# A change to a kernel

A Trainium2 kernel in raw Bass. Each change is traced through the code before it is run; then its result is given, and at the end why.

## The inputs

From the reference program:

~~~python
D_MODEL = 1024
BATCH = 1
SEQ = 512
DEPTH = 2
N_MIXERS = 2
N_Q_HEADS = 16
N_KV_HEADS = 2
HEAD_DIM = 64
QKV_DIM = (N_Q_HEADS + 2 * N_KV_HEADS) * HEAD_DIM
WINDOW = 128
ATTN_BLOCK = 128
N_REL_BUCKETS = 32
REL_MAX_DISTANCE = 128
CONV_DIM = D_MODEL
CONV_WIDTH = 3
N_GROUPS = 4
EXPERTS_PER_GROUP = 8
N_EXPERTS = N_GROUPS * EXPERTS_PER_GROUP
TOP_K_IN_GROUP = 2
EXPERT_FF = 512
MOE_BLOCK = 128
RMS_EPS = 1e-5
N_ATTN_LAYERS = (DEPTH + 1) // 2
N_CONV_LAYERS = DEPTH // 2
kernel_name = "hybrid_swa_shortconv_hmoe"
_drawn_inputs = setup_inputs
def setup_inputs(seed: int = 0) -> dict:
    key = jax.random.key(seed)
    ks = jax.random.split(key, 24)
    f32 = jnp.float32
    nrm = lambda k, shape, s: (jax.random.normal(k, shape, f32) * s)
    D = D_MODEL
    return {
        "x": nrm(ks[0], (BATCH, SEQ, D), 1.0),
        "norm_mix": 1.0 + nrm(ks[1], (DEPTH, D), 0.02),
        "norm_ffn": 1.0 + nrm(ks[2], (DEPTH, D), 0.02),
        "final_norm": 1.0 + nrm(ks[3], (D,), 0.02),
        "rel_bias": nrm(ks[4], (N_REL_BUCKETS, N_Q_HEADS), 0.5),
        "attn_w_qkv": nrm(ks[5], (N_ATTN_LAYERS, D, QKV_DIM), D ** -0.5),
        "attn_b_qkv": nrm(ks[6], (N_ATTN_LAYERS, QKV_DIM), 0.02),
        "attn_w_o": nrm(ks[7], (N_ATTN_LAYERS, N_Q_HEADS * HEAD_DIM, D), (N_Q_HEADS * HEAD_DIM) ** -0.5),
        "attn_b_o": nrm(ks[8], (N_ATTN_LAYERS, D), 0.02),
        "attn_sinks": nrm(ks[9], (N_ATTN_LAYERS, N_Q_HEADS), 1.0),
        "conv_w_in": nrm(ks[10], (N_CONV_LAYERS, D, 3 * CONV_DIM), D ** -0.5),
        "conv_w": nrm(ks[11], (N_CONV_LAYERS, CONV_WIDTH, CONV_DIM), CONV_WIDTH ** -0.5),
        "conv_w_out": nrm(ks[12], (N_CONV_LAYERS, CONV_DIM, D), CONV_DIM ** -0.5),
        "moe_w_group": nrm(ks[13], (DEPTH, D, N_GROUPS), D ** -0.5),
        "moe_b_group": nrm(ks[14], (DEPTH, N_GROUPS), 0.01),
        "moe_w_expert": nrm(ks[15], (DEPTH, D, N_EXPERTS), D ** -0.5),
        "moe_b_expert": nrm(ks[16], (DEPTH, N_EXPERTS), 0.01),
        "moe_w_gate_up": nrm(ks[17], (DEPTH, N_EXPERTS, D, 2 * EXPERT_FF), D ** -0.5),
        "moe_w_down": nrm(ks[18], (DEPTH, N_EXPERTS, EXPERT_FF, D), EXPERT_FF ** -0.5),
    }
def setup_inputs(seed=0):
    import zlib
    import numpy as np
    out = dict(_drawn_inputs(seed))
    spreads = {}
    factors = {}
    for name, (base, spread) in spreads.items():
        noise = np.random.default_rng([zlib.crc32(name.encode()), seed]).standard_normal(out[name].shape)
        drawn = base * np.exp(spread * noise) if base else spread * noise
        out[name] = __import__('jax').numpy.asarray(drawn.astype(out[name].dtype))
    for name, factor in factors.items():
        out[name] = (out[name] * factor).astype(out[name].dtype)
    return out
~~~

## The kernel

This version passes the check below. Parts that the changes do not touch are left out, as marked.

~~~python
from contextlib import ExitStack
import concourse.bass as bass
from concourse import mybir
P = 128
F32R = mybir.dt.float32r
F32 = mybir.dt.float32
I32 = mybir.dt.int32
U32 = mybir.dt.uint32
ALU = mybir.AluOpType
ACT = mybir.ActivationFunctionType
X = mybir.AxisListType.X
BLOCK = 64
BIG_SLOTS = 2
SMALL_SLOTS = 2
RMS_EPS = 1e-5
MASKED = -1e30
PAD = -3e38
WINDOW = 128
BUCKETS = 32
ARENA = 13328
MAX_DIST = 128
def bucket_bounds():
    import math
    import numpy as np
    exact = BUCKETS // 2
    d = np.arange(WINDOW)
    far = exact + (np.log(np.maximum(d, exact).astype(np.float32) / exact) / math.log(MAX_DIST / exact)
                   * (BUCKETS - exact)).astype(np.int32)
    b = np.where(d < exact, d, np.minimum(far, BUCKETS - 1))
    return [(k, int(d[b == k].min()), int(d[b == k].max())) for k in range(BUCKETS) if (b == k).any()]
def build_trunk(nc, x, norm_mix, norm_ffn, final_norm, rel_bias, w_qkv, b_qkv, w_o, b_o, sinks,
                w_in, conv_w, w_out, w_group, b_group, w_expert, b_expert, w_gate_up, w_down, out):
    _, T, D = x.shape
    TT, DT = T // P, D // P
    L, E = w_gate_up.shape[0], w_gate_up.shape[1]
    FF = w_down.shape[2]
    FT = FF // P
    NG = w_group.shape[2]
    EG = E // NG
    H = sinks.shape[1]
    HD = 64
    KV = (w_qkv.shape[2] - H * HD) // (2 * HD)
    HG = H // KV
    GP = 8
    NR = GP + E
    ROUNDS = T // BLOCK
    HALF = D // 2
    PAIRS = E // 2
    LAST_CUTS = 4
    NONE = 2 * T
    with ExitStack() as ctx:
        def sb(name, shape, dt=F32):
            return ctx.enter_context(nc.sbuf_tensor(name, shape, dt))
        def sem(name):
            return ctx.enter_context(nc.semaphore(name))
# ... lines 56 to 61 left out
        with ExitStack() as first:
            plain = {k: first.enter_context(nc.sbuf_tensor(k, shape, F32)) for k, shape in shared.items()}
        rounded = {k: sb(k + "_parts", shape, F32R) for k, shape in shared.items()}
        big, small, xr, xt, arena = (plain[k] for k in shared)
        h = sb("h", [P, TT, D])
        gain = sb("gain", [P, D])
        ident = sb("ident", [P, P])
        upper = sb("upper", [P, P])
        ones = sb("ones", [P, P])
# ... lines 71 to 84 left out
        ps = [ctx.enter_context(nc.psum_tensor(f"ps{i}", [P, 512], F32)) for i in range(8)]
        toeplitz = nc.dram_tensor("toeplitz", [H, 3 * P], F32, kind="Internal").ap()
        rows_dram = [nc.dram_tensor(f"rows{l}", [2 * NONE, HALF], F32, kind="Internal").ap() for l in range(L)]
        class Carve:
            def __init__(self, at=0):
                self.at = at
            def __call__(self, *shape):
                n = 1
                for s in shape:
                    n *= s
                a = arena[:, self.at:self.at + n]
                self.at += n
                assert self.at <= ARENA, self.at
                if len(shape) == 1:
                    return a
                names = "abcd"[:len(shape)]
                return a.rearrange(f"p ({' '.join(names)}) -> p {' '.join(names)}",
                                   **{k: s for k, s in zip(names[1:], shape[1:])})
# ... lines 103 to 124 left out
        def backwards(a):
            *lead, (step, n) = [list(x) for x in a.ap]
            return bass.AP(tensor=a.tensor, offset=a.offset + (n - 1) * step, ap=[*lead, [-step, n]])
        def parts(a):
            return bass.AP(tensor=rounded[a.tensor.name], offset=a.offset, ap=[list(x) for x in a.ap])
# ... lines 130 to 141 left out
        rt = cut(TT, 256)
        xg = cut(DT, 2 * BLOCK)
        silu = cut(2, FF)
# ... lines 145 to 147 left out
        x_high = cut(TT, D)
        y_rows = cut(2, HALF)
        dcol = cut(TT, 2)
        where_f = cut(2)
        where = cut(2).bitcast(I32)
        picked = rt.rearrange("p t c -> p (t c)")
        hid = gain[:].rearrange("p (j f) -> p j f", j=2)
        early = xt[:].rearrange("p (a k b) c -> p a k (b c)", a=2, k=2)
        stage = [early[:, 0], early[:, 1], late[:, 0], late[:, 1]]
        assert L == 2 and T == 512 and D == 1024 and HG == 8 and KV == 2
        x_in = [sem(f"x_in{t}") for t in range(TT)]
        rows_done = sem("rows_done")
        consts_ready = sem("consts_ready")
# ... lines 161 to 245 left out
        over = [Stage(f"o{l}") for l in range(L)]
        round_ready = [sem(f"round_ready{l}") for l in range(L)]
        over_in = [sem(f"over_in{l}") for l in range(L)]
        QUARTERS = 4
        QC = D // QUARTERS
        BIG_EXPERT = [2, 2 + E + QUARTERS + 1]
        BIG_CONV = 2 + E
        def big_slot(n):
            return n % BIG_SLOTS
        def big_loaded(eng, n, more=0):
            own = sum(big_slot(m) == big_slot(n) for m in range(BIG_CONV - 1, BIG_CONV + QUARTERS + 1) if m < n)
            eng.wait_ge(big_in[big_slot(n)], 16 * (n // BIG_SLOTS + 1 - own) + 16 * more)
        def down_slot(odd, j):
            return (late.rearrange("p a b c -> p (a b) c"), xt[:].rearrange("p (a b) c -> p a (b c)", a=FT))[j] \
                if odd else small[:, j]
        def down_loaded(eng, l, i, odd, j):
            eng.wait_ge(down_in[odd][j], 16 * (i + 1 + l * PAIRS // 2))
        CONV_SPLIT = DT
        KV_W = DT * 2 * KV * HD
        def query_weights(j):
            return big[:, 0, :, j * P:(j + 1) * P], \
                spare[:, KV_W + j % 2 * D:KV_W + (j % 2 + 1) * D].rearrange("p (k n) -> p k n", n=P)
        def queries(n):
            return big[:, 0, n, :].rearrange("p (j c) -> p j c", c=P)
        def key_value_weights():
            return [spare[:, a:a + KV_W].rearrange("p (k n) -> p k n", k=DT) for a in (0, 2 * KV_W)]
        def mix_weights(k):
            return big[:, 1, k, :], spare[:, k * D:(k + 1) * D]
        unit_scores = [scores[:, 0], scores[:, 1], big[:, 0, TT:TT + 2, :].rearrange("p a (b c) -> p (a b) c", c=2 * P)]
        def turned_bank(u, f):
            return ps[(4, 5, 7)[(4 * u + f) % 3]]
        CONV_W = DT * 3 * P
        def conv_weights(j):
            q = j * P // QC
            w = big[:, big_slot(BIG_CONV + q)].rearrange("p a b -> p (a b)")[:, 0:DT * 3 * QC].rearrange(
                "p (a n) -> p a n", n=QC)[:, :, j * P - q * QC:(j + 1) * P - q * QC]
            return w, spare[:, j % 2 * CONV_W:(j % 2 + 1) * CONV_W].rearrange("p (a n) -> p a n", n=P)
        def out_weights(k):
            at = 2 * CONV_W + k * D if k < 2 else (k - 2) * D
            return big[:, big_slot(BIG_CONV + QUARTERS), k, :], spare[:, at:at + D]
        def out_weights_wait(eng, k):
            if k >= 2:
                eng.wait_ge(gates_ps, DT - 1 if k < 5 else DT)
        block = ctx.enter_context(nc.Block())
        @block.sync
        def _(sp):
            def load_big(n, src, dst):
                sp.dma_start(dst, src).then_inc(big_in[big_slot(n)], 16)
            def load_experts_over(l):
                sp.wait_ge(route_ready, l + 1)
                most = sp.value_load(fullest[0:1, 0:1], min_val=0, max_val=T)
                with sp.If(most > BLOCK):
                    with sp.Fori(1, ROUNDS) as r:
                        with sp.If(most > r * BLOCK):
                            with sp.Fori(0, PAIRS) as i:
                                sp.wait_ge(over[l].selected, r * PAIRS + i + (1 - PAIRS))
                                for j in range(2):
                                    e = bass.ds(i * 2 + j, 1)
                                    sp.dma_start(big[:, j], w_gate_up[l, e, :, :].rearrange(
                                        "a (p k) n -> p (a k) n", p=P)).then_inc(over_in[l], 16)
                                    sp.dma_start(small[:, j], w_down[l, e, :, :].rearrange(
                                        "a (p k) n -> p (a k) n", p=P)).then_inc(over_in[l], 16)
                            sp.wait_ge(over[l].down_done, r * E)
                            sp.sem_inc(sp_mark, 1)
                        with sp.Else():
# ... lines 311 to 316 left out
            def load_up(l, es, free):
                for j in range(2):
                    n = BIG_EXPERT[l] + j
                    sp.wait_ge(*free[j])
                    load_big(n, w_gate_up[l, es[j], :, :].rearrange("a (p k) n -> p (a k) n", p=P),
                             big[:, big_slot(n)])
            def load_down(l, es, odd, free):
                for j in range(2):
                    sp.wait_ge(*free[j])
                    sp.dma_start(down_slot(odd, j), w_down[l, es[j], :, :].rearrange("a (p k) n -> p (a k) n", p=P))\
                        .then_inc(down_in[odd][j], 16)
            def load_experts(l, big_free, small_free):
                def experts_of(i):
                    return [bass.ds(i * 2 + j, 1) for j in range(2)]
                def after_up(i):
                    return [(main[l].gu_done, i * 2 - 1 + j) for j in range(2)]
                def after_down(i):
                    return [(main[l].down_done, i * 2 - 3 + j) for j in range(2)]
# ... lines 335 to 350 left out
            def load_rows(l):
                sp.wait_ge(rows_done, l + 1)
                for t in range(TT):
                    sp.dma_start(stage[t], rows_dram[l].rearrange("(k t p c) d -> t p k (c d)", k=2, p=P, c=2)[t])\
                        .then_inc(rows_in[t], 16)
# ... lines 356 to 361 left out
            load_big(0, w_qkv[0, :, 0:H * HD].rearrange("(k p) n -> p k n", p=P), big[:, 0])
            sp.dma_start(bo, b_o[0:1, :].to_broadcast([P, D])).then_inc(bo_in, 16)
            sp.wait_ge(toe_ready, 1)
            sp.dma_start(toeplitz, toe[0:H, :]).then_inc(toe_out, 16)
# ... lines 366 to 373 left out
            sp.dma_start(wr[:, :, GP:NR], w_expert[0].rearrange("(p k) n -> p k n", p=P)).then_inc(router_in[0], 16)
            sp.dma_start(br[:, 0:NG], b_group[0:1, :].to_broadcast([P, NG])).then_inc(router_in[0], 16)
            sp.dma_start(br[:, GP:NR], b_expert[0:1, :].to_broadcast([P, E])).then_inc(router_in[0], 16)
            load_experts(0, [(pT_ps, 4 * TT * KV), (mix_ps, 2 * TT)], [(mix_ps, 2 * TT), (mix_ps, 2 * TT)])
            load_experts_over(0)
# ... lines 379 to 403 left out
        def _(pool):
            nc.gpsimd.memset(eps[:], RMS_EPS).then_inc(eps_ready, 1)
            nc.gpsimd.memset(ident[:], 0.0).then_inc(pool_step, 1)
            nc.gpsimd.memset(ones[:], 1.0).then_inc(pool_step, 1)
            nc.gpsimd.iota(iota[:], [[1, BLOCK]], base=0, channel_multiplier=0,
                           allow_small_or_imprecise_dtypes=True).then_inc(consts_ready, 1)
            nc.gpsimd.iota(base[:], [[-P, TT]], base=NONE, channel_multiplier=-1,
                           allow_small_or_imprecise_dtypes=True).then_inc(consts_ready, 1)
            pool.wait_ge(pool_step, 2)
            nc.gpsimd.affine_select(out=ident[:], in_=ident[:], compare_op=ALU.not_equal, fill=1.0,
# ... lines 414 to 437 left out
            def scatter(S, l, j, i):
                pool.wait_ge(S.row_ready[j], i + 1)
                pool.sem_inc(pool_mark, 1)
                nc.gpsimd.indirect_dma_start(
                    out=rows_dram[l], out_offset=bass.IndirectOffsetOnAxis(ap=where[:, j:j + 1], axis=0),
                    in_=y_rows[:, j, :], in_offset=None,
                    bounds_check=2 * NONE - 1, oob_is_err=False).then_inc(S.scattered[j], 16)
            for l in range(L):
                S = main[l]
# ... lines 447 to 456 left out
                with pool.If(most > BLOCK):
                    with pool.Fori(1, ROUNDS) as r:
                        with pool.If(most > r * BLOCK):
                            with pool.Fori(0, PAIRS) as i:
                                for j in range(2):
                                    scatter(over[l], l, j, r * PAIRS + i - PAIRS)
                                for j in range(2):
                                    pool.wait_ge(over[l].scattered[j], (r * PAIRS + i + (1 - PAIRS)) * 16)
                        with pool.Else():
                            pool.nop()
# ... lines 467 to 474 left out
        def _(act):
            def load_gain(i):
                src = [norm_mix[0:1, :], norm_ffn[0:1, :], norm_mix[1:2, :], norm_ffn[1:2, :],
                       final_norm.rearrange("(a d) -> a d", a=1)][i]
                act.dma_start(gain[:], src.to_broadcast([P, D])).then_inc(gain_in, 16)
            def load_router(l):
                act.dma_start(wr[:, :, 0:NG], w_group[l].rearrange("(p k) n -> p k n", p=P)).then_inc(router_in[l], 16)
                act.dma_start(wr[:, :, GP:NR], w_expert[l].rearrange("(p k) n -> p k n", p=P)).then_inc(router_in[l], 16)
                act.dma_start(br[:, 0:NG], b_group[l:l + 1, :].to_broadcast([P, NG])).then_inc(router_in[l], 16)
                act.dma_start(br[:, GP:NR], b_expert[l:l + 1, :].to_broadcast([P, E])).then_inc(router_in[l], 16)
            def root(i, t):
                if i == 0:
                    act.wait_ge(x_in[t], 16)
                elif i % 2 == 1:
                    act.wait_ge(mix_used, TT * (i - 1) + 2 * t + 2)
                else:
                    act.wait_ge(h_ready, TT * (i // 2 - 1) + t + 1)
                nc.scalar.activation(x_high[:, t] if i % 2 else squares_at, h[:, t, :], ACT.Square,
                                     accum_out=ss[:, t:t + 1]).then_inc(squares, 1)
                act.wait_ge(squares, TT * i + t + 1)
                if i > 0:
                    act.wait_ge(xr_ready, TT * (i - 1) + t + 1)
                nc.scalar.activation(rstd[:, t:t + 1], ss[:, t:t + 1], ACT.Sqrt,
                                     bias=eps[:], scale=1.0 / D).then_inc(root_ready, 1)
            def take_turned(i, t):
                if i in (0, 2):
                    if i == 2 and t == 0:
                        act.wait_ge(h_ready, 2)
                    for half in range(2):
                        act.wait_ge(xt_ps, 8 * i + 2 * t + half + 1)
                        nc.scalar.activation(parts(xt[:, 4 * half:4 * half + 4, t * P:(t + 1) * P]),
                                             ps[(2 * t + half) % 4][:].rearrange("p (a b) -> p a b", b=P), ACT.Copy)\
                            .then_inc(xt_high, 1)
                    return
                act.wait_ge(xt_ps, 8 * i + 2 * t + 1)
                nc.scalar.activation(xt[:, 0:4, t * P:(t + 1) * P],
                                     ps[2 * t % 4][:].rearrange("p (a b) -> p a b", b=P), ACT.Copy).then_inc(xt_even, 1)
                nc.scalar.activation(parts(x_high[:, t]), xr[:, t, :], ACT.Copy).then_inc(x_high_ready, 1)
            def norm(i):
                for t in range(TT):
                    root(i, t)
                    if t >= 1 and i < 4:
                        take_turned(i, t - 1)
                if i < 4:
                    take_turned(i, TT - 1)
                    act.wait_ge(xr_ready, TT * (i + 1))
                if i in (0, 2):
                    load_gain(i + 1)
# ... lines 523 to 526 left out
            def split_high(w, high):
                nc.scalar.activation(parts(high), w, ACT.Copy).then_inc(w_high, 1)
            norm(0)
            big_loaded(act, 0)
# ... lines 531 to 535 left out
            nc.scalar.activation(keys[HD:P, 0, :], keys[0:HD, 0, :], ACT.Copy)
            nc.scalar.activation(keys[0:HD, 1, :], keys[HD:P, 1, :], ACT.Copy).then_inc(keys_ready, 1)
            def att_exp(u):
                b = u % 3
                act.wait_ge(peak_ready, u + 1)
                hi = P if u < KV else 2 * P
                nc.scalar.activation(sink_e[:, b, :], sink_e[:, b, :], ACT.Exp).then_inc(sink_ready, 1)
                for k in range(HG):
                    nc.scalar.activation(unit_scores[b][:, k, 0:hi], unit_scores[b][:, k, 0:hi], ACT.Exp,
                                         bias=peak[:, b, k:k + 1], accum_out=sums[:, b, k:k + 1])\
                        .then_inc(probs_ready, 1)
            def att_scale(u):
                b = u % 3
                hi = P if u < KV else 2 * P
                act.wait_ge(rden_ready, 2 * u + 2)
                for k in range(HG // 2, HG):
                    nc.scalar.activation(unit_scores[b][:, k, 0:hi], unit_scores[b][:, k, 0:hi], ACT.Copy,
                                         scale=rden[:, b, k:k + 1]).then_inc(scaled_act, 1)
            def att_turn(u):
                for f in range(4):
                    act.wait_ge(pT_ps, 4 * u + f + 1)
                    nc.scalar.activation(probsT[:, 2 * f:2 * f + 2],
                                         turned_bank(u, f)[:].rearrange("p (a c q) -> p a c q", a=2, c=2),
                                         ACT.Copy).then_inc(pT_ready, 1)
            def att_take_out(u):
                n, g = u // KV, u % KV
                act.wait_ge(o_ps, u + 1)
                nc.scalar.activation(parts(xt[:, 4 * g:4 * g + 4, n * P:(n + 1) * P]),
                                     ps[6][:].rearrange("p (a b) -> p a b", b=P), ACT.Copy).then_inc(oT_high, 1)
            U = TT * KV
            att_exp(0)
# ... lines 567 to 574 left out
            def router(l):
                act.wait_ge(shift_ready, 2 * l + 1)
                nc.scalar.activation(rt[:, :, 16:20], rt[:, :, 16:20], ACT.Exp).then_inc(exp_ready, 1)
                act.wait_ge(shift_ready, 2 * l + 2)
                nc.scalar.activation(rt[:, :, 20:21], rt[:, :, 20:21], ACT.Exp).then_inc(exp_ready, 1)
            def take_picked(S, i):
                act.wait_ge(S.gathered, i * 2 + 1)
                for half in range(2):
                    ins = nc.scalar.activation(picked[:, half * HALF:(half + 1) * HALF], ps[half][:], ACT.Copy)
                ins.then_inc(S.rows_taken, 1)
            def take(S, i):
                act.wait_ge(S.gathered, i * 2 + 2)
                for half in range(2):
                    ins = nc.scalar.activation(xg[:, 4 * half:4 * half + 4, :],
                                               ps[half][:].rearrange("p (a b) -> p a b", a=4), ACT.Copy)
                ins.then_inc(S.rows_taken, 1)
            def swish(S, n, j):
                act.wait_ge(S.gu_done, n + 1)
                nc.scalar.activation(silu[BLOCK:P, j, :], ps[2 + j][0:BLOCK, :], ACT.Silu).then_inc(S.silu_ready, 1)
            def take_hidden(S, n, j):
                act.wait_ge(S.turned, n + 1)
                nc.scalar.activation(hidT[:, j], ps[4 + j][:, 0:FT * BLOCK].rearrange("p (a b) -> p a b", a=FT),
                                     ACT.Copy).then_inc(S.hidT_ready, 1)
            def pair(S, i, last=False):
                for j in range(2):
                    swish(S, i * 2 + j, j)
                take_hidden(S, i * 2, 0)
                if not last:
                    take_picked(S, i + 1)
                take_hidden(S, i * 2 + 1, 1)
                if not last:
                    take(S, i + 1)
            def experts(l):
                S = main[l]
# ... lines 609 to 633 left out
            def split_conv(j):
                if j * P % QC == 0:
                    q = j * P // QC
                    act.wait_ge(conv_in[q % 2], 16 * 3 * (q // 2 + 1))
                if j >= 2:
                    act.wait_ge(gates_ps, j - 1)
                else:
                    act.wait_ge(rows_done, 1)
                split_high(*conv_weights(j))
            def split_out(ks):
                for k in ks:
                    out_weights_wait(act, k)
                    split_high(*out_weights(k))
# ... lines 647 to 652 left out
            for j in range(DT):
                act.wait_ge(gates_ps, j + 1)
                if j >= 2:
                    act.wait_ge(conv_ready, j - 1)
                nc.scalar.activation(c_gate[:, j % 2, :], ps[3 * (j % 2) + 1][:], ACT.Copy).then_inc(c_ready, 1)
                if j + 2 < DT:
                    split_conv(j + 2)
# ... lines 660 to 670 left out
        def _(pe):
            def turn_tile(i, t):
                pe.wait_ge(xr_ready, TT * i + t + 1)
                for half in range(2):
                    f = 2 * t + half
                    if f >= 4:
                        pe.wait_ge(xt_odd if half else xt_even, TT * i + (f - 4) // 2 + 1)
                    for a in range(4):
                        d = half * 4 + a
                        mm = nc.tensor.transpose(ps[f % 4][:, a * P:(a + 1) * P],
                                                 xr[:, t, d * P:(d + 1) * P], ident[:])
                    mm.then_inc(xt_ps, 1)
                if t == TT - 1:
                    pe.wait_ge(xt_even, TT * (i + 1))
                    pe.wait_ge(xt_odd, TT * (i + 1))
            def turn(i):
                for t in range(TT):
                    turn_tile(i, t)
            def split_product(bank, left, left_low, right, right_low, start, stop):
                for a, b in ((left, right), (left, right_low), (left_low, right)):
                    mm = nc.tensor.matmul(bank, parts(a), parts(b), start=start and a is left and b is right,
                                          stop=stop and a is left_low)
                return mm
# ... lines 694 to 720 left out
            U = TT * KV
# ... lines 722 to 771 left out
            for u in range(U):
# ... lines 773 to 775 left out
                att_out(u)
            def logits(l, t):
                if t == 0:
                    pe.wait_ge(router_in[l], 16 * (4 + (3 if l else 0)))
                pe.wait_ge(xt_even, TT * (2 * l + 1) + t + 1)
                pe.wait_ge(xt_odd, TT * (2 * l + 1) + t + 1)
                for d in range(DT):
                    mm = nc.tensor.matmul(ps[4][:, t * NR:(t + 1) * NR], xt[:, d, t * P:(t + 1) * P], wr[:, d, :],
                                          start=(d == 0), stop=(d == DT - 1))
                mm.then_inc(logits_ps, 1)
            def project(first, i, product):
                for t in range(TT):
                    for ks in ([range(5), range(5, DT)] if t == 0 else [range(DT)]):
                        for half in range(2):
                            f = 2 * t + half
                            if f >= 2:
                                pe.wait_ge(mix_used, first + f - 1)
                            for k in ks:
                                mm = product(ps[6 + f % 2][:], t, half, k)
                            if k == DT - 1:
                                mm.then_inc(mix_ps, 1)
                    if t >= 1:
                        turn_tile(i, t - 1)
                    if t >= 2:
                        logits(i // 2, t - 2)
                logits(i // 2, TT - 2)
                turn_tile(i, TT - 1)
                logits(i // 2, TT - 1)
            def attention_product(bank, t, half, k):
                if t == 0 and half == 0:
                    pe.wait_ge(wo_split, k + 1)
                w, high = mix_weights(k)
                cols = slice(half * HALF, (half + 1) * HALF)
                return split_product(bank, xt[:, k, t * P:(t + 1) * P], xt_low[:, k, t], high[:, cols], w[:, cols],
                                     k == 0, k == DT - 1)
            pe.wait_ge(oT_ready, U)
            project(0, 1, attention_product)
            def router(l):
                pe.wait_ge(mask_ready, l + 1)
                ranks = ps[5][:, 0:TT * E].rearrange("p (t e) -> p t e", e=E)
                nc.tensor.matmul(ranks[:, 0:TT], upper[:], rt[:, :, 224:256], start=True, stop=False)
                for t in range(TT - 1):
                    mm = nc.tensor.matmul(ranks[:, t + 1:TT], ones[:],
                                          rt[:, t:t + 1, 224:256].to_broadcast([P, TT - 1 - t, E]),
                                          start=False, stop=(t == TT - 2))
                mm.then_inc(rank_ps, 1)
                for t in range(TT):
                    mm = nc.tensor.matmul(ps[7][:, 0:E], ones[:], rt[:, t, 224:256], start=(t == 0), stop=(t == TT - 1))
                mm.then_inc(rank_ps, 1)
            def pick(S, i):
                pe.wait_ge(S.selected, i + 1)
                for t in range(TT):
                    for x in (x_high, xr):
                        for half in range(2):
                            mm = nc.tensor.matmul(ps[half][:], parts(sel[:, t].rearrange("p j s -> p (j s)")),
                                                  parts(x[:, t, half * HALF:(half + 1) * HALF]),
                                                  start=(t == 0 and x is x_high), stop=(t == TT - 1 and x is xr))
                mm.then_inc(S.gathered, 1)
            def turn_picked(S, i):
                for t in range(TT):
                    nc.tensor.matmul(ps[4][:, 0:2], parts(sel[:, t].rearrange("p j s -> p (j s)")), parts(dcol[:, t, :]),
                                     start=(t == 0), stop=(t == TT - 1))
                pe.wait_ge(S.rows_taken, i * 2 + 1)
                for d in range(DT):
                    mm = nc.tensor.transpose(ps[d // 4][:, (d % 4) * P:(d % 4 + 1) * P],
                                             picked[:, d * P:(d + 1) * P], ident[:])
                mm.then_inc(S.gathered, 1)
            def gate_up(S, j, w, cuts=None):
                for k in range(DT):
                    if cuts and k % (DT // LAST_CUTS) == 0:
                        pe.wait_ge(cuts[k * LAST_CUTS // DT], 16)
                    for half in range(2):
                        mm = nc.tensor.matmul(ps[2 + j][half * BLOCK:(half + 1) * BLOCK, :],
                                              xg[:, k, j * BLOCK:(j + 1) * BLOCK], w[:, k, half * FF:(half + 1) * FF],
                                              start=(k == 0), stop=(k == DT - 1))
                mm.then_inc(S.gu_done, 1)
            def turn_hidden(S, n, j):
                pe.wait_ge(S.hid_ready, n + 1)
                pe.sem_inc(pe_mark, 1)
                for k in range(FT):
                    mm = nc.tensor.transpose(ps[4 + j][:, k * BLOCK:(k + 1) * BLOCK],
                                             hid[BLOCK:P, j, k * P:(k + 1) * P], ident[BLOCK:P, BLOCK:P])
                mm.then_inc(S.turned, 1)
            def down(S, n, j, w):
                pe.wait_ge(S.hidT_ready, n + 1)
                for k in range(FT):
                    for half in range(2):
                        mm = nc.tensor.matmul(ps[6 + j][half * BLOCK:(half + 1) * BLOCK, :], hidT[:, j, k, :],
                                              w[:, k, half * HALF:(half + 1) * HALF],
                                              start=(k == 0), stop=(k == FT - 1))
                mm.then_inc(S.down_done, 1)
            def experts(l):
                S = main[l]
                b0 = BIG_EXPERT[l]
                pe.wait_ge(x_split, TT * (l + 1))
                pick(S, 0)
                turn_picked(S, 0)
                def up(i, j):
                    big_loaded(pe, b0 + j, i)
                    if j == 0:
                        pe.wait_ge(S.rows_taken, i * 2 + 2)
                    gate_up(S, j, big[:, big_slot(b0 + j)])
                def turn(m, odd, j):
                    turn_hidden(S, (m * 2 + odd) * 2 + j, j)
                def finish(m, odd, j):
                    down_loaded(pe, l, m, odd, j)
                    down(S, (m * 2 + odd) * 2 + j, j, down_slot(odd, j))
                def pair(m, odd):
                    i = m * 2 + odd
                    up(i, 0)
                    up(i, 1)
                    pe.wait_ge(S.where_ready, i + 1)
                    turn(m, odd, 0)
                    pick(S, i + 1)
                    finish(m, odd, 0)
                    turn(m, odd, 1)
                    turn_picked(S, i + 1)
                    finish(m, odd, 1)
# ... lines 894 to 905 left out
                with pe.If(most > BLOCK):
                    with pe.Fori(1, ROUNDS) as r:
                        with pe.If(most > r * BLOCK):
                            with pe.Fori(0, PAIRS) as i:
                                q = r * PAIRS + i - PAIRS
                                pick(over[l], q)
                                turn_picked(over[l], q)
                                pe.wait_ge(over[l].rows_taken, q * 2 + 2)
                                pe.wait_ge(over[l].where_ready, q + 1)
                                pe.wait_ge(over_in[l], (r * PAIRS + i + (1 - PAIRS)) * 64)
                                for j in range(2):
                                    gate_up(over[l], j, big[:, j])
                                for j in range(2):
                                    turn_hidden(over[l], q * 2 + j, j)
# ... lines 920 to 939 left out
            def conv_product(bank, t, half, k):
                if t == 0 and half == 0:
                    pe.wait_ge(w_split, CONV_SPLIT + DT + k + 1)
                w, high = out_weights(k)
                cols = slice(half * HALF, (half + 1) * HALF)
                rows = slice(t * P, (t + 1) * P)
                return split_product(bank, gated[:, k, rows], gated_low[:, k, rows], high[:, cols], w[:, cols],
                                     k == 0, k == DT - 1)
# ... lines 948 to 952 left out
        def _(dve):
            steps = [0]
            V = nc.vector
            def step(ins):
                ins.then_inc(dve_step, 1)
                steps[0] += 1
                dve.wait_ge(dve_step, steps[0])
            def norm_tile(i, t):
                dve.wait_ge(root_ready, TT * i + t + 1)
                step(V.reciprocal(rstd[:, t:t + 1], rstd[:, t:t + 1]))
                if t == 0:
                    dve.wait_ge(gain_in, 16 * (i + 1))
                out, hs, gs = xr[:, t, :], h[:, t, :], gain[:]
                if i in (1, 3):
                    out = out.rearrange("q (k p) -> q p k", p=P)
                    hs, gs = (a.rearrange("q (p k) -> q p k", p=P) for a in (hs, gs))
                V.scalar_tensor_tensor(out=out, in0=hs, scalar=rstd[:, t:t + 1],
                                       in1=gs, op0=ALU.mult, op1=ALU.mult).then_inc(xr_ready, 1)
            def take_turned(i, t):
                if i in (0, 2):
                    for half in range(2):
                        dve.wait_ge(xt_high, TT * i + 2 * t + half + 1)
                        ds = slice(4 * half, 4 * half + 4)
                        V.tensor_tensor(parts(xt_low[:, ds, t]), ps[(2 * t + half) % 4][:].rearrange(
                            "p (a b) -> p a b", b=P), parts(xt[:, ds, t * P:(t + 1) * P]), ALU.subtract)\
                            .then_inc(xt_odd if half else xt_even, 1)
                    return
                dve.wait_ge(xt_ps, 8 * i + 2 * t + 2)
                V.tensor_copy(xt[:, 4:8, t * P:(t + 1) * P],
                              ps[(2 * t + 1) % 4][:].rearrange("p (a b) -> p a b", b=P)).then_inc(xt_odd, 1)
            def norm(i, produce, ahead=False):
                if ahead:
                    produce(0)
                for t in range(TT):
                    if not ahead:
                        produce(t)
                    elif t + 1 < TT:
                        produce(t + 1)
                    norm_tile(i, t)
                    if t >= 1 and i < 4:
                        take_turned(i, t - 1)
                if i < 4:
                    take_turned(i, TT - 1)
            step(V.memset(toe[0:H, :], MASKED))
            norm(0, lambda t: dve.wait_ge(x_in[t], 16))
            dve.wait_ge(small_ps, 1)
            for b, lo, hi in bucket_bounds():
                x0, x1 = P - 1 + lo, P + hi
                ins = V.tensor_copy(toe[0:H, x0:x1], ps[6][0:H, b:b + 1].to_broadcast([H, x1 - x0]))
            ins.then_inc(toe_ready, 1)
            V.tensor_copy(bq, ps[6][:, BUCKETS:BUCKETS + DT + 2])
            step(V.tensor_copy(sink.rearrange("q g (p i) -> q g p i", p=2),
                               sink_row.rearrange("q (g i p) -> q g p i", g=KV, p=2)))
            def split_low(n, w, high):
                dve.wait_ge(w_high, n + 1)
                V.tensor_tensor(parts(w), w, parts(high), ALU.subtract).then_inc(w_split, 1)
# ... lines 1009 to 1011 left out
            for g in range(KV):
                half = slice(g * HD, (g + 1) * HD)
                ins = V.tensor_scalar(backwards(keys[half, g, :]), ps[4][half, :], bk[half, :], None, ALU.add)
            ins.then_inc(qk_ready, 1)
            dve.wait_ge(qk_ps, 2)
            V.tensor_scalar(backwards(valuesT), ps[5][:], bv, None, ALU.add).then_inc(qk_ready, 1)
# ... lines 1018 to 1027 left out
            U = TT * KV
            def att_bias(u):
# ... lines 1030 to 1033 left out
                for hh in range(HG):
# ... lines 1035 to 1037 left out
                    ins = V.tensor_tensor_reduce(unit_scores[b][:, k, 0:hi], ps[k // 2][:, (k % 2) * 2 * P:(k % 2) * 2 * P + hi],
                                                 bias[:, g, k, 0:hi], 1.0, PAD, ALU.add, ALU.max, peak[:, b, k:k + 1])
                    ins.then_inc(score_ready, 1)
                dve.wait_ge(score_ready, HG * (u + 1))
                step(V.tensor_tensor(peak[:, b, :], peak[:, b, :], sink[:, g, :], ALU.max))
# ... lines 1043 to 1058 left out
            def att_take_out(u):
                n, g = u // KV, u % KV
                dve.wait_ge(oT_high, u + 1)
                V.tensor_tensor(parts(xt_low[:, 4 * g:4 * g + 4, n]), ps[6][:].rearrange("p (a b) -> p a b", b=P),
                                parts(xt[:, 4 * g:4 * g + 4, n * P:(n + 1) * P]), ALU.subtract).then_inc(oT_ready, 1)
# ... lines 1064 to 1071 left out
            att_take_out(U - 1)
            dve.wait_ge(h_biased, TT)
            def add_mix(l):
                def add(t):
                    for half in range(2):
                        f = 2 * t + half
                        dve.wait_ge(mix_ps, 2 * TT * l + f + 1)
                        hs = h[:, t, half * HALF:(half + 1) * HALF]
                        V.tensor_tensor(hs, ps[6 + f % 2][:], hs, ALU.add).then_inc(mix_used, 1)
                    dve.wait_ge(mix_used, 2 * TT * l + 2 * t + 2)
                return add
            def add_rows(l):
                def add(t):
                    dve.wait_ge(rows_in[t], 16 * (l + 1))
                    step(V.scalar_tensor_tensor(out=h[:, t, :], in0=stage[t][:, 0, :], scalar=gate1[:, t:t + 1],
                                                in1=h[:, t, :], op0=ALU.mult, op1=ALU.add))
                    V.scalar_tensor_tensor(out=h[:, t, :], in0=stage[t][:, 1, :], scalar=gate2[:, t:t + 1],
                                           in1=h[:, t, :], op0=ALU.mult, op1=ALU.add).then_inc(h_ready, 1)
                    dve.wait_ge(h_ready, TT * l + t + 1)
                return add
            def router(l):
# ... lines 1093 to 1098 left out
                i1, i2 = rt[:, :, 29:30], rt[:, :, 30:31]
                prod = rt[:, :, 132:164]
                ig, em = rt[:, :, 104:112], rt[:, :, 112:120]
                idx = rt[:, :, 120:128].bitcast(U32)
                gs, s2 = rt[:, :, 128:129], rt[:, :, 129:130]
                m2 = rt[:, :, 192:224]
                m12 = rt[:, :, 224:256]
                io = iota[:, 0:E].unsqueeze(1).to_broadcast([P, TT, E])
                dve.wait_ge(logits_ps, TT * (l + 1))
                step(V.tensor_tensor(lg, ps[4][:, 0:TT * NR].rearrange("p (t n) -> p t n", t=TT),
                                     br[:].unsqueeze(1).to_broadcast([P, TT, NR]), ALU.add))
                for t in range(TT):
                    ins = V.max(gm[:, t, :], gp[:, t, :])
# ... lines 1112 to 1135 left out
                step(V.tensor_tensor(m12, io, i1.to_broadcast([P, TT, E]), ALU.is_equal))
                V.tensor_tensor(m12, m12, m2, ALU.add).then_inc(mask_ready, 1)
                dve.wait_ge(mask_ready, l + 1)
                V.scalar_tensor_tensor(out=dest[:], in0=m2, scalar=-float(T),
# ... lines 1140 to 1155 left out
            def select(S, pair_at):
                ranks = rank[:, :, pair_at]
                V.tensor_tensor(parts(sel), iota[:].unsqueeze(1).unsqueeze(1).to_broadcast([P, TT, 2, BLOCK]),
                                ranks.unsqueeze(3).to_broadcast([P, TT, 2, BLOCK]), ALU.is_equal)
                V.tensor_copy(parts(dcol), dest[:, :, pair_at]).then_inc(S.selected, 1)
            def hidden(S, n, j):
                dve.wait_ge(S.silu_ready, n + 1)
                V.tensor_tensor(hid[BLOCK:P, j, :].rearrange("q (k p) -> q p k", p=P),
                                silu[BLOCK:P, j, :].rearrange("q (p k) -> q p k", p=P),
                                ps[2 + j][BLOCK:P, :].rearrange("q (p k) -> q p k", p=P), ALU.mult)\
                    .then_inc(S.hid_ready, 1)
            def find_rows(S, i, taken=None):
                dve.wait_ge(S.gathered, i * 2 + 2)
                if taken is not None:
                    dve.wait_ge(S.row_ready[0], taken)
                for j in range(2):
                    for c in range(2):
                        ins = V.tensor_scalar(where_f[c * BLOCK:(c + 1) * BLOCK, j:j + 1],
                                              ps[4][j * BLOCK:(j + 1) * BLOCK, j:j + 1], -2.0, float(2 * NONE + c),
                                              ALU.mult, ALU.add)
                ins.then_inc(S.where_ready, 1)
            def take_rows(S, n, i, j, free=None):
                dve.wait_ge(S.down_done, n + 1)
                if j == 0:
                    dve.wait_ge(S.where_ready, i + 1)
                    if free is not None:
                        for b in range(2):
                            dve.wait_ge(S.scattered[b], free)
                    V.tensor_copy(where, where_f)
                V.tensor_copy(y_rows[:, j, :], ps[6 + j][:]).then_inc(S.row_ready[j], 1)
            def experts(l):
                S = main[l]
                find_rows(S, 0)
                def pair(i, free, last=False):
                    if not last:
                        select(S, bass.ds(i * 2 + 2, 2))
                    hidden(S, i * 2, 0)
                    hidden(S, i * 2 + 1, 1)
                    take_rows(S, i * 2, i, 0, free)
                    if not last:
                        find_rows(S, i + 1, i + 1)
                    take_rows(S, i * 2 + 1, i, 1)
# ... lines 1198 to 1203 left out
                with dve.If(most > BLOCK):
                    for j in range(2):
                        dve.wait_ge(S.scattered[j], 16 * PAIRS)
                    with dve.Fori(1, ROUNDS) as r:
                        with dve.If(most > r * BLOCK):
# ... lines 1209 to 1211 left out
                            with dve.Fori(0, PAIRS) as i:
# ... lines 1213 to 1219 left out
                                for j in range(2):
                                    dve.wait_ge(over[l].scattered[j], (q + 1) * 16)
                        with dve.Else():
                            dve.nop()
# ... lines 1224 to 1258 left out
_INS = ['x', 'norm_mix', 'norm_ffn', 'final_norm', 'rel_bias', 'attn_w_qkv', 'attn_b_qkv', 'attn_w_o',
        'attn_b_o', 'attn_sinks', 'conv_w_in', 'conv_w', 'conv_w_out', 'moe_w_group', 'moe_b_group',
        'moe_w_expert', 'moe_b_expert', 'moe_w_gate_up', 'moe_w_down']
_OUT = ((1, 512, 1024), 'float32')
def kernel(**inputs):
# ... lines 1264 to 1269 left out
    for name in _INS:
        a = _np.ascontiguousarray(inputs[name])
        arrays[f"in_{name}_dram"] = a
        args.append(nc.dram_tensor(f"in_{name}_dram", a.shape, _mybir.dt.from_np(a.dtype), kind="ExternalInput").ap())
    args.append(nc.dram_tensor("out_dram", _OUT[0], _mybir.dt.from_np(_np.dtype(_OUT[1])), kind="ExternalOutput").ap())
# ... lines 1275 to 1278 left out
~~~

## The check

Each version is built for the chip and then run in the instruction-level simulator with its race detector on. The run must end, and the outputs must be finite and agree with the reference within bounds. A version can fail by a data race, a semaphore race, a deadlock, NaN or inf, wrong values, a read of memory that it has not written, or a refusal by the build. The simulator fills memory that was never written with NaN and refuses most reads of bytes that still belong to an earlier tile.

## Change 1, to the kernel above

~~~diff
--- before.py
+++ after.py
@@ -512,8 +512,10 @@
                 nc.scalar.activation(parts(x_high[:, t]), xr[:, t, :], ACT.Copy).then_inc(x_high_ready, 1)
             def norm(i):
                 for t in range(TT):
+                    if t >= 1 and i in (1, 3):
+                        take_turned(i, t - 1)
                     root(i, t)
-                    if t >= 1 and i < 4:
+                    if t >= 1 and i in (0, 2):
                         take_turned(i, t - 1)
                 if i < 4:
                     take_turned(i, TT - 1)
@@ -578,16 +580,16 @@
                 act.wait_ge(shift_ready, 2 * l + 2)
                 nc.scalar.activation(rt[:, :, 20:21], rt[:, :, 20:21], ACT.Exp).then_inc(exp_ready, 1)
             def take_picked(S, i):
-                act.wait_ge(S.gathered, i * 2 + 1)
+                act.wait_ge(S.gathered, i * 3 + 1)
                 for half in range(2):
-                    ins = nc.scalar.activation(picked[:, half * HALF:(half + 1) * HALF], ps[half][:], ACT.Copy)
-                ins.then_inc(S.rows_taken, 1)
+                    nc.scalar.activation(picked[:, half * HALF:(half + 1) * HALF], ps[half][:], ACT.Copy)\
+                        .then_inc(S.rows_taken, 1)
             def take(S, i):
-                act.wait_ge(S.gathered, i * 2 + 2)
                 for half in range(2):
-                    ins = nc.scalar.activation(xg[:, 4 * half:4 * half + 4, :],
-                                               ps[half][:].rearrange("p (a b) -> p a b", a=4), ACT.Copy)
-                ins.then_inc(S.rows_taken, 1)
+                    act.wait_ge(S.gathered, i * 3 + half + 2)
+                    nc.scalar.activation(xg[:, 4 * half:4 * half + 4, :],
+                                         ps[half][:].rearrange("p (a b) -> p a b", a=4), ACT.Copy)\
+                        .then_inc(S.rows_taken, 1)
             def swish(S, n, j):
                 act.wait_ge(S.gu_done, n + 1)
                 nc.scalar.activation(silu[BLOCK:P, j, :], ps[2 + j][0:BLOCK, :], ACT.Silu).then_inc(S.silu_ready, 1)
@@ -783,6 +785,10 @@
                     mm = nc.tensor.matmul(ps[4][:, t * NR:(t + 1) * NR], xt[:, d, t * P:(t + 1) * P], wr[:, d, :],
                                           start=(d == 0), stop=(d == DT - 1))
                 mm.then_inc(logits_ps, 1)
+            def keep_busy(n):
+                for _ in range(n):
+                    nc.tensor.matmul(ps[5][:], ident[:], ident[:].unsqueeze(1).to_broadcast([P, 4, P]),
+                                     start=True, stop=True)
             def project(first, i, product):
                 for t in range(TT):
                     for ks in ([range(5), range(5, DT)] if t == 0 else [range(DT)]):
@@ -794,13 +800,14 @@
                                 mm = product(ps[6 + f % 2][:], t, half, k)
                             if k == DT - 1:
                                 mm.then_inc(mix_ps, 1)
+                            if t >= 1 and half == 0:
+                                turn_tile(i, t - 1)
                     if t >= 1:
-                        turn_tile(i, t - 1)
-                    if t >= 2:
-                        logits(i // 2, t - 2)
-                logits(i // 2, TT - 2)
+                        logits(i // 2, t - 1)
+                keep_busy(3)
                 turn_tile(i, TT - 1)
                 logits(i // 2, TT - 1)
+                keep_busy(5)
             def attention_product(bank, t, half, k):
                 if t == 0 and half == 0:
                     pe.wait_ge(wo_split, k + 1)
@@ -819,6 +826,7 @@
                                           rt[:, t:t + 1, 224:256].to_broadcast([P, TT - 1 - t, E]),
                                           start=False, stop=(t == TT - 2))
                 mm.then_inc(rank_ps, 1)
+            def count(l):
                 for t in range(TT):
                     mm = nc.tensor.matmul(ps[7][:, 0:E], ones[:], rt[:, t, 224:256], start=(t == 0), stop=(t == TT - 1))
                 mm.then_inc(rank_ps, 1)
@@ -835,11 +843,13 @@
                 for t in range(TT):
                     nc.tensor.matmul(ps[4][:, 0:2], parts(sel[:, t].rearrange("p j s -> p (j s)")), parts(dcol[:, t, :]),
                                      start=(t == 0), stop=(t == TT - 1))
-                pe.wait_ge(S.rows_taken, i * 2 + 1)
                 for d in range(DT):
+                    if d % 4 == 0:
+                        pe.wait_ge(S.rows_taken, i * 4 + d // 4 + 1)
                     mm = nc.tensor.transpose(ps[d // 4][:, (d % 4) * P:(d % 4 + 1) * P],
                                              picked[:, d * P:(d + 1) * P], ident[:])
-                mm.then_inc(S.gathered, 1)
+                    if d % 4 == 3:
+                        mm.then_inc(S.gathered, 1)
             def gate_up(S, j, w, cuts=None):
                 for k in range(DT):
                     if cuts and k % (DT // LAST_CUTS) == 0:
@@ -869,11 +879,12 @@
                 b0 = BIG_EXPERT[l]
                 pe.wait_ge(x_split, TT * (l + 1))
                 pick(S, 0)
+                count(l)
                 turn_picked(S, 0)
                 def up(i, j):
                     big_loaded(pe, b0 + j, i)
                     if j == 0:
-                        pe.wait_ge(S.rows_taken, i * 2 + 2)
+                        pe.wait_ge(S.rows_taken, i * 4 + 4)
                     gate_up(S, j, big[:, big_slot(b0 + j)])
                 def turn(m, odd, j):
                     turn_hidden(S, (m * 2 + odd) * 2 + j, j)
@@ -910,7 +921,7 @@
                                 q = r * PAIRS + i - PAIRS
                                 pick(over[l], q)
                                 turn_picked(over[l], q)
-                                pe.wait_ge(over[l].rows_taken, q * 2 + 2)
+                                pe.wait_ge(over[l].rows_taken, q * 4 + 4)
                                 pe.wait_ge(over[l].where_ready, q + 1)
                                 pe.wait_ge(over_in[l], (r * PAIRS + i + (1 - PAIRS)) * 64)
                                 for j in range(2):
@@ -989,7 +1000,7 @@
                     elif t + 1 < TT:
                         produce(t + 1)
                     norm_tile(i, t)
-                    if t >= 1 and i < 4:
+                    if t >= 1 and i in (0, 2):
                         take_turned(i, t - 1)
                 if i < 4:
                     take_turned(i, TT - 1)
@@ -1075,6 +1086,8 @@
                 def add(t):
                     for half in range(2):
                         f = 2 * t + half
+                        if half == 1 and t >= 1:
+                            take_turned(2 * l + 1, t - 1)
                         dve.wait_ge(mix_ps, 2 * TT * l + f + 1)
                         hs = h[:, t, half * HALF:(half + 1) * HALF]
                         V.tensor_tensor(hs, ps[6 + f % 2][:], hs, ALU.add).then_inc(mix_used, 1)
@@ -1165,7 +1178,7 @@
                                 ps[2 + j][BLOCK:P, :].rearrange("q (p k) -> q p k", p=P), ALU.mult)\
                     .then_inc(S.hid_ready, 1)
             def find_rows(S, i, taken=None):
-                dve.wait_ge(S.gathered, i * 2 + 2)
+                dve.wait_ge(S.gathered, i * 3 + 3)
                 if taken is not None:
                     dve.wait_ge(S.row_ready[0], taken)
                 for j in range(2):
~~~

### Trace

**1. The hunks in order.**
- ACT `norm`: for i = 1, 3, `take_turned(i, t-1)` moves ahead of `root(i, t)`; touches `xt`, `x_high`, `xt_even`.
- ACT `take_picked`/`take`: `gathered` goes from 2 to 3 per pair, `rows_taken` from 2 to 4; touches banks 0 and 1, `picked`, `xg`.
- PE `keep_busy`: new matmuls into `ps[5]`.
- PE `project`: `turn_tile(i, t-1)` moves between the halves, `logits(t-1)` comes one tile earlier, and `keep_busy(3)` and `keep_busy(5)` are added.
- PE `router` is cut: the `ps[7]` counts become `count(l)`.
- PE `turn_picked`: waits and increments per half.
- PE `experts`: `count(l)` after `pick(S, 0)`; `up` waits for `i * 4 + 4`.
- PE overflow loop: `q * 4 + 4`.
- DVE `norm`, `add_mix`: odd-norm `take_turned` moves into `add(t)`, half 1.
- DVE `find_rows`: waits for `i * 3 + 3`.

**2. Does the reordered projection stop?** The calls of `norm(1, ...)` and `norm(3, ...)` are left out; the printed default is `ahead=False`. On that default, DVE runs add(0), norm_tile(0), then add(1) half 0, take(0), half 1. PE runs both halves of t=0, then t=1 half 0 (`mix_ps` 3), `turn_tile(i, 0)`, half 1 (`mix_ps` 4), `logits(0)`. take(0) needs `xt_ps` 8i+2, and `turn_tile(i, 0)` needs `xr_ready` TT*i+1, already given by norm_tile(0). ACT runs root(0), take(0), root(1).
At t=2, half 1 (f=5) wants `mix_used` first+4, the end of add(1); take(0) inside it is already fed. At t=3, `turn_tile(i, 2)` uses f=4 and 5, needing the first `xt_even` and `xt_odd`, both from take(0). Tile 3 is taken by the trailing `take_turned(i, TT - 1)`. No cycle on the default order.

**3. Does the earlier take overwrite a live operand?** take(t-1) writes `xt[:, :, (t-1)*P:t*P]`. The attention product of tile t-1 read those columns, and both its halves precede `turn_tile(i, t-1)` on PE; the Trainium skill's TensorE page says that matmuls start and complete in program order. Product t reads the next columns. `x_high[:, t-1]` had already been written by `root(i, t-1)`, whose completion is waited for through `squares`. The exact placement of `gated` is left out. Nothing printed makes a conflict.

**4. `keep_busy` and logits.** The moving operand is `[P, 4, P]`, 512 fp32 columns, so the output is one bank; `ident` is an SBUF operand long since built. Its writes to `ps[5]` share a queue with the later `ranks` group, which opens with `start=True`. Attention's last readers of `ps[5]` precede `pe.wait_ge(oT_ready, U)` through the dependence of the output on `pT_ready`; the full `att_out` is left out. For the convolution the deciding gate lines are left out. The logits groups in `ps[4]` remain sequential and each uses its own columns, so a later `first_mm` clears bits but no finished data.

**5. Are the new pair counts consistent?** For i=0: pick makes `gathered` 1; ACT copies banks 0 and 1 into `picked`, making `rows_taken` 1 and 2. PE transposes d=0..3 after 1, reading only `picked[:, 0:512]` and refilling bank 0; d=4..7 after 2. `gathered` becomes 2 and 3, and ACT takes bank 0 after 2 and bank 1 after 3, reaching 4. `up(0, 0)` waits for 4.
For i=1: pick makes 4, `take_picked` waits for 3+1=4, the transposes wait for 5 and 6, the takes for 5 and 6, and `up` for 8. At i=15 the values are 46, 61/62, 47/48 and 64. `find_rows` waits for 3, 6, ..., 48, after the small `ps[4]` group. Overflow uses the same functions with q, and its wait is changed too. These counts close.

**6. Who needs the moved count?** `count(l)` gives the second `rank_ps` increment of the layer, and now follows `pick(S, 0)`, which waits for `S.selected` 1. If DVE waited for that second increment before its first select, the engines would stop. Those router lines on DVE are left out; `experts` on DVE starts with `find_rows(S, 0)`, so the first select lies earlier, but its place against the wait is not shown. No finding rests on this.

**7. Do the bytes that `count` reads survive until then?** It reads:

`nc.tensor.matmul(ps[7][:, 0:E], ones[:], rt[:, t, 224:256], ...)`

`rt` is `cut(TT, 256)`, 1024 floats per partition. The kernel also has `picked = rt.rearrange("p t c -> p (t c)")`: the same 1024 floats. Thus `rt[:, t, 224:256]` is `picked` columns 224–255, 480–511, 736–767 and 992–1023.

ACT writes all of `picked` in `take_picked(S, 0)` after `act.wait_ge(S.gathered, i * 3 + 1)`, value 1. That value comes from the last matmul of `pick(S, 0)`. Formerly the `ps[7]` matmuls preceded `pick` on PE, so `gathered` 1 covered their reads. Now the order is:

`pick(S, 0)` / `count(l)` / `turn_picked(S, 0)`

The increment is posted before `count` runs. ACT may write columns 0–511 while PE reads 224–255 and 480–511, then the second half while PE reads the others.

**8. Does another wait separate them?** `count` posts `rank_ps`, but the printed ACT `take_picked` waits only on `gathered`. PE's `rows_taken` waits come after `count`, and order PE behind ACT, not ACT behind `count`. PE queue order binds no other engine: the Trainium skill's overview says that engines run in parallel and meet only through semaphores. The opening of ACT `experts` is left out, so a wait there on something downstream of `count` cannot be excluded, but none is printed. If ACT wins, the counts feeding `fullest` would come from activations rather than masks.

**9. Remaining places.** `ps[7]` itself is next written by `down` with j=1, in PE order after `count`; DVE's read of it is left out. `take_hidden`, `swish` and the scatter counts are untouched.

**10. Forecast.** The fault visible in printed lines is the unordered pair in layer 0: PE reading the mask in `rt` for `count(0)` against ACT overwriting the same bytes as `picked` once `gathered` is 1. It ranks above the unseen-order question of step 6, which rests on lines not printed. The race detector should meet a data race first; a pass would need a left-out ACT wait.

Verdict before the run: it fails with a data race (chance of passing: 24 in 100).

### Result

The version failed with a data race.

~~~text
RaceCondition: Single-core race (core 0)
WRITE(arena) without proper synchronization with prior op READ(arena) which is PE instruction #767, but this WRITE is only synchronized with PE instructions through #766.
Prior Instruction I-2372 :  PE Matmult out=[dt.float32@ps7_set:[[512, 128], [1, 32]]] in=[dt.float32@arena_set+4320:[[13328, 128], [1, 32]], dt.float32@ones_set:[[128, 128], [1, 128]]] start_tensor_calc=True stop_tensor_calc=False tile_size=(128, 128) tile_position=(0, 0) 
Current Instruction I-1030 : ACT Activation wait:S[gathered_m0]>=1 out=[dt.float32@arena_set+4096:[[13328, 128], [1, 512]]] in=[dt.float32@ps0_set:[[512, 128], [1, 512]], 0, 1, 0] func=ActivationFunctionType.Copy  update:S[rows_taken_m0]++1
~~~

## Trying a fix

Step 7 found this. PE #767 is the first matmul of `count(0)`: its read at arena 4320 is `rt` column 224 (4096 + 224). ACT's `gathered_m0` >= 1 reaches only #766, the end of `pick(S, 0)`. With `picked` over the same bytes, the mask reads must precede that increment or ACT must wait for them, in either layer.

~~~diff
--- before.py
+++ after.py
@@ -879,6 +879,6 @@
                 b0 = BIG_EXPERT[l]
                 pe.wait_ge(x_split, TT * (l + 1))
+                count(l)
                 pick(S, 0)
-                count(l)
                 turn_picked(S, 0)
                 def up(i, j):
~~~

With `count(l)` ahead of `pick(S, 0)`, the increment of `gathered` that ACT awaits also covers the mask reads, as it did before the change, and no semaphore total moves. `count` needs only the mask, so it adds no dependence on the select. The remaining risk is a second fault hidden by the first, such as the earlier takes, the left-out readers of `ps[5]`, or layer 1; the pair counts close on the printed lines. Chance of passing: 84 in 100.

The patched version passed the check.

The run confirms that the reordered projection, the earlier takes, `keep_busy` and the new pair counts pass together with the swap; none was tested alone, and the patched version was not run on a chip. The patch cures the fault. It gives up only the place of `count(l)` behind `pick(S, 0)`. An ACT wait on `rank_ps` before the first `take_picked` would be another place; it was not tried.

## Why change 1 failed

A wait covers PE work only up to the instruction that posts the increment it counts. The rule comes from the code and the message.

A chip is exposed too: the Trainium skill's overview calls unsynchronised access by parallel engines a real hazard, so the counts could come from activations. The failing version was not run there.

The trace in hindsight. Steps 7 and 8 decided it, and both hold: the `rt`/`picked` alias, then the increment posted before `count`. The pair counts of step 5 hold too.

Steps 2, 3, 4, 6 and 8 rested partly on left-out lines. The message settles step 8: no hidden ACT wait orders this write. The patched version keeps the projection order, so the stop considered in step 2 does not occur in its run. It counts before it picks, so its pass does not answer the question of step 6. The message of the failing run answers it for layer 0: the write had passed its wait for `gathered` 1, so `pick(S, 0)` had got `S.selected` 1, and only then did PE come to `count(0)`; DVE's first select does not wait for the count. No second fault was established.

To carry over. When a read is moved past the instruction that posts an increment, find every buffer aliasing its operand and check whether a writer on another engine is released by that increment, with no other wait that covers the read.
